# A change to a kernel

A Trainium2 kernel in raw Bass. Each change is traced through the code before it is run; then its result is given, and at the end why.

## The inputs

From the reference program:

~~~python
D_MODEL = 1024
BATCH = 1
SEQ = 256
DEPTH = 1
D_MIX = D_MODEL
ATTN_HEAD_DIM = 64
ATTN_HEADS = (D_MIX // 2) // ATTN_HEAD_DIM
ATTN_WIDTH = ATTN_HEADS * ATTN_HEAD_DIM
DILATED_PATTERNS = ((128, 1), (512, 4), (2048, 16))
ALIBI_MAX_BIAS = 8.0
HGRN_KEY_DIM = 128
HGRN_VAL_DIM = 128
HGRN_HEADS = (D_MIX - ATTN_WIDTH) // HGRN_VAL_DIM
HGRN_WIDTH = HGRN_HEADS * HGRN_VAL_DIM
HGRN_FDIM = HGRN_HEADS * HGRN_KEY_DIM
HGRN_CHUNK = 64
IN_SPLITS = (ATTN_WIDTH, ATTN_WIDTH, ATTN_WIDTH, HGRN_FDIM, HGRN_FDIM, HGRN_FDIM, HGRN_WIDTH, HGRN_WIDTH)
D_IN = 3 * ATTN_WIDTH + 3 * HGRN_FDIM + 2 * HGRN_WIDTH
N_EXPERTS = 16
CAPACITY_FACTOR = 2
D_FF_EXPERT = D_MODEL
NORM_EPS = 1e-6
NEG_INF = -1e30
HEAD_DIM = 64
D_RWKV = D_MODEL // 2
RWKV_HEADS = D_RWKV // HEAD_DIM
DECAY_LORA = 64
ICL_LORA = 64
GATE_LORA = 128
RWKV_GN_EPS = 64e-5
D_MOBA = D_MODEL // 2
MOBA_HEADS = D_MOBA // HEAD_DIM
MOBA_BLOCK = 256
MOBA_TOPK = 3
MOBA_Q_CHUNK = 32
D_SSM = D_MODEL // 2
def setup_inputs(seed=0):
    out = dict(first_inputs(seed))
    for name, value in second_inputs(seed + 1).items():
        if name != "x":
            out[name + "_2"] = value
    return out
def setup_inputs(seed=0):
    import zlib
    import numpy as np
    out = dict(_drawn_inputs(seed))
    spreads = {}
    factors = {'attn_q_norm_w': 5.498,
     'attn_k_norm_w': 5.786,
     'hgrn_lb_fwd': 4.572,
     'hgrn_lb_bwd': 6.532,
     'hgrn_out_norm_w': 3.288,
     'norm2_w': 2.838,
     'rwkv_w2_2': 5.016,
     'rwkv_a0_2': 8.0,
     'rwkv_k_k_2': 37.032,
     'rwkv_k_a_2': 5.346,
     'rwkv_ln_w_2': 34.56,
     'rwkv_ln_b_2': 64.0,
     'ssm_a_re_2': 200.0,
     'ssm_glu_b_2': 58.331,
     'gate_b_2': 4.498,
     'router_group_b_2': 19.154,
     'router_expert_b_2': 17.732,
     'ln2_b_2': 2.735,
     'ssm_a_im_2': 53.736,
     'ssm_b_re_2': 57.872,
     'ssm_b_im_2': 64.0,
     'ssm_c_re_2': 64.0,
     'ssm_c_im_2': 64.0,
     'ssm_log_dt_2': 46.176}
    for name, (base, spread) in spreads.items():
        noise = np.random.default_rng([zlib.crc32(name.encode()), seed]).standard_normal(out[name].shape)
        drawn = base * np.exp(spread * noise) if base else spread * noise
        out[name] = jnp.asarray(drawn.astype(out[name].dtype))
    for name, factor in factors.items():
        out[name] = (out[name] * factor).astype(out[name].dtype)
    return out
~~~

## The kernel

This version passes the check below. Parts that the changes do not touch are left out, as marked.

~~~python
from contextlib import ExitStack
import numpy as np
import concourse.bass as bass
from concourse import mybir
F32 = mybir.dt.float32
ALU = mybir.AluOpType
ACT = mybir.ActivationFunctionType
AXX = mybir.AxisListType.X
P = 128
SEQ = 256
NT = SEQ // P
DM = 1024
KD = DM // P
# ... lines 14 to 18 left out
NG, EPG = 4, 8
NSLOT = 2 * SEQ
ROOM = 64
# ... lines 22 to 26 left out
RMS_EPS, LN_EPS, GN_EPS = 1e-6, 1e-5, 64e-5
# ... lines 28 to 66 left out
ROW_VECTORS = [("out_norm_w", 128), ("router_b", 36), ("mu", 1536), ("w0", HW), ("a0", HW), ("k_k", HW),
               ("k_a", HW), ("r_k", HW), ("gn_w", HW), ("gn_b", HW), ("ln1_w", DM), ("ln1_b", DM),
               ("ln2_w", DM), ("ln2_b", DM)]
SHARED = {
# ... lines 71 to 76 left out
    "pu_out0": ("n1_rows", 2), "ssm_bT": ("n1_T", 4), "ssm_rotated": ("p1_out0", 6),
# ... lines 78 to 105 left out
class Stage:
    def __init__(self, tensor=None, vector=None, scalar=None, gpsimd=None, sync=None, done=None, held=(),
                 mag=None, v=None, y=None, parts=None):
        self.parts = parts
        self.tensor, self.vector, self.scalar, self.gpsimd, self.sync = tensor, vector, scalar, gpsimd, sync
        self.done, self.held, self.mag, self.v, self.y = done, held, mag, v, y
def in_parts(tensor, vector, scalar, **other):
# ... lines 113 to 117 left out
    return Stage(tensor=whole(tensor), vector=whole(vector), scalar=whole(scalar),
# ... lines 119 to 133 left out
class Columns:
    def __init__(self, tensor, start, end):
        self.tensor, self.free_list, self.held, self.log = tensor, [(start, end)], {}, {}
    def take(self, name, n, top=False):
        order = list(enumerate(self.free_list))
        for j, (a, b) in reversed(order) if top else order:
            if b - a >= n:
                a = b - n if top else a
                self.free_list[j] = (self.free_list[j][0], a) if top else (a + n, b)
                self.held[name] = self.log[name] = (a, a + n)
                return self.tensor[:, a:a + n]
        raise MemoryError(f"{name} {n} {self.free_list} {self.held}")
    def release(self, *names):
        for name in names:
            self.free_list.append(self.held.pop(name))
        merged = []
        for a, b in sorted(self.free_list):
            if merged and merged[-1][1] == a:
                merged[-1] = (merged[-1][0], b)
            elif a < b:
                merged.append((a, b))
        self.free_list = merged
# ... lines 156 to 159 left out
def two_blocks(nc, D, const_at, stop=99):
    ctx = ExitStack()
    sems = {}
    def inc(name):
        while name in SHARED:
            name = SHARED[name][0]
        if name not in sems:
            sems[name] = ctx.enter_context(nc.semaphore(name))
        return sems[name]
    def count(name, n):
        base, first = 0, name
        while name in SHARED:
            base += SHARED[name][1]
            name = SHARED[name][0]
        return inc(first), n + base
    with ctx:
# ... lines 176 to 179 left out
        cols = Columns(arena, SLOTS * UNIT, TOTAL)
# ... lines 181 to 191 left out
        vec_sb = cols.take("vec", n_vec)
        vec, a = {}, 0
        for name, n in COLUMN_VECTORS:
            vec[name] = vec_sb[:, a:a + n]
# ... lines 196 to 216 left out
        ident = const("ident")
        begin = ctx.enter_context(nc.sbuf_tensor("begin", [1, E2 + 8], mybir.dt.int32))
        x_sb = cols.take("x", NT * DM).rearrange("p (t d) -> p t d", t=NT)
        def bank(b, n=512):
            return psum[:, b, 0:n]
        def banks(b, n):
            return psum[:, b:b + n, :].rearrange("p b n -> p (b n)")
        class Chain:
            def __init__(self, eng, name):
                self.eng, self.name, self.n = eng, name, 0
            def __call__(self, ins):
                self.n += 1
                ins.then_inc(inc(self.name), 1)
# ... lines 230 to 266 left out
        def load_unit(sp, u, unit):
            src, k, n = unit
# ... lines 269 to 271 left out
            sp.dma_start(slot(u, k, n), src).then_inc(inc(f"slot_loaded{slot_number(u)}"), 16)
        def load_inputs(sp):
            sp.dma_start(x_sb, D["x"].rearrange("(t p) d -> p t d", p=P)).then_inc(inc("x_loaded"), 16)
            sp.dma_start(const_sb[:, 0:STAYS], D["consts"][:, 0:STAYS]).then_inc(inc("first_loaded"), 16)
            sp.dma_start(vec_sb, D["vectors"][:, 0:n_vec]).then_inc(inc("first_loaded"), 16)
            load_unit(sp, 0, first_units[0])
            sp.dma_start(const_sb[:, STAYS:], D["consts"][:, STAYS:n_const]).then_inc(inc("const_loaded"), 16)
            sp.dma_start(rows_a, row_source("out_norm_w", "router_b")).then_inc(inc("const_loaded"), 16)
            sp.dma_start(w_router.rearrange("p (k e) -> p k e", k=KD), D["w_router"].rearrange("k p e -> p k e"))\
# ... lines 281 to 328 stand in the diff
                the_chain["v"] = Chain(dve, "vector_step")
            return the_chain["v"]
        def achain(act):
            if "a" not in the_chain:
                the_chain["a"] = Chain(act, "scalar_step")
# ... lines 334 to 338 left out
        def project(tag, lhs, ready, jobs, lanes=2, v_copy=None, a_copy=None, after=(), places=(0, 1, 2, 3), by_k=None):
            n_places = len(places)
            v_copy = v_copy or (lambda dve, out, src: dve.tensor_copy(out, src))
            a_copy = a_copy or (lambda act, out, src: act.activation(out, src, ACT.Copy))
            def tensor(pe):
                pe.wait_ge(*count(*ready))
                for sem, n in after:
                    pe.wait_ge(*count(sem, n))
                finished = 0
                for j, (u, kind, sub, n, kt, out) in enumerate(jobs):
                    w = slot(u, kt, n)
                    unit_ready(pe, u)
                    if j >= n_places:
                        pe.wait_ge(*count(f"{tag}_out{(j - n_places) % lanes}", (j - n_places) // lanes + 1))
                    b = bank(places[j % n_places])
                    blocks = [(b[:, 0:n], None)] if kind == "tok" else \
                        [(b[:, e * SEQ:(e + 1) * SEQ], (2 * sub + e) * P) for e in range(2)]
                    for o, c in blocks:
                        for k in range(kt):
                            if by_k and j == 0 and c == 0 and k % 2 == 0:
                                pe.wait_ge(*count(*by_k(k)))
                            if kind == "tok":
                                mm = pe.matmul(o, lhs[:, k, sub * P:(sub + 1) * P], w[:, k, :],
                                               start=(k == 0), stop=(k == kt - 1))
                            else:
                                mm = pe.matmul(o, w[:, k, c:c + P], lhs[:, k, :],
                                               start=(k == 0), stop=(k == kt - 1))
                            if finished:
                                mm.then_inc(inc("units_used"), 1)
                                finished = 0
                            if kind == "tok" and k == kt // 2 - 1 or kind == "T" and k == kt - 1 and c // P % 2 == 0:
                                yield
                    mm.then_inc(inc(tag + "_product"), 1)
                    finished = j + 1 == len(jobs) or jobs[j + 1][0] != u
                    if j + 1 < len(jobs):
                        yield
                pe.wait_ge(*count(tag + "_product", len(jobs)))
                pe.sem_inc(inc("units_used"), 1)
            def copies(eng, lane, copy):
                for j, (u, kind, sub, n, kt, out) in enumerate(jobs):
                    if j % lanes == lane:
                        eng.wait_ge(*count(tag + "_product", j + 1))
                        b = bank(places[j % n_places])
                        src = b[:, 0:n] if kind == "tok" else b.rearrange("p (e s) -> p e s", e=2)
                        copy(eng, out, src).then_inc(inc(f"{tag}_out{lane}"), 1)
                        yield
            return in_parts(tensor, lambda dve: copies(dve, 0, v_copy), lambda act: copies(act, 1, a_copy),
# ... lines 386 to 396 stand in the diff
        jobs = [(3 + u, "tok", t, 512, KD, qkv[:, t, 512 * u:512 * u + 512]) for u in range(3) for t in range(NT)]
        proj1 = project("p1", hT, ("n1_T", KD // 2), jobs, after=[("hg_sigmoids", 6)], places=(3,), **by_scalar)
        jobs = [(6 + u, "tok", t, 512, KD, ig[:, t, 512 * u:512 * u + 512]) for u in range(2) for t in range(NT)]
        proj2 = project("p2", hT, ("n1_T", KD // 2), jobs, after=[*proj1.done, ("hg_low", 1)], places=(3, 2), **by_scalar)
        def attention_by_pairs(tag, src, inputs_done, out, mask, norm, qkT=None, banks_free=(), out_banks=(7, 7), second_free=()):
            if qkT is None:
# ... lines 403 to 409 left out
            qk = src[:, :, 0:2 * HW]
            if norm:
                sq, ms, sd = second_half, tiny(32), tiny(32)
# ... lines 413 to 416 left out
            def prepare(dve):
                step = vchain(dve)
                dve.wait_ge(*count(tag + "_squares", NT))
                step(dve.tensor_reduce(ms, sq.rearrange("p (h d) -> p h d", d=HD), AXX, ALU.add))
                dve.tensor_scalar(ms, ms, 1.0 / HD, RMS_EPS, ALU.mult, ALU.add).then_inc(inc(tag + "_ms"), 1)
                yield
                dve.wait_ge(*count(tag + "_sd", 1))
                step(dve.reciprocal(sd, sd))
                for t in range(NT):
                    v = qk[:, t].rearrange("p (h d) -> p h d", d=HD)
                    last = dve.tensor_tensor(v, v, along(sd[:, 16 * t:16 * t + 16], HD, 2), ALU.mult)
                    last.then_inc(inc(tag + "_rows"), 1)
                yield
                for j in range(4):
                    dve.wait_ge(*count(tag + "_turned", j + 1))
                    o, i = qkT[:, 2 * j:2 * j + 2], bank(4 + j).rearrange("p (e s) -> p e s", e=2)
                    w = vec["q_w"] if j < 2 else vec["k_w"]
                    dve.tensor_scalar(o, i, w, HD ** -0.5 if j < 2 else 1.0, ALU.mult, ALU.mult)\
                       .then_inc(inc(tag + "_T"), 1)
                yield
            def gpsimd(pool):
                pool.wait_ge(*count("p1_out0", 4))
                for t in range(NT):
                    pool.tensor_tensor(sq.rearrange("p (t c) -> p t c", t=NT)[:, t], qk[:, t], qk[:, t], ALU.mult)\
                        .then_inc(inc(tag + "_squares"), 1)
            def tensor(pe):
                if norm:
                    pe.wait_ge(*count(tag + "_rows", NT))
# ... lines 445 to 447 left out
                for j in range(4):
                    for c in (2 * j, 2 * j + 1):
                        for t in range(NT):
                            mm = pe.transpose(bank(4 + j)[:, (c % 2) * SEQ + t * P:(c % 2) * SEQ + (t + 1) * P],
                                              src[:, t, c * P:(c + 1) * P], ident)
                    mm.then_inc(inc(tag + "_turned"), 1)
                yield
                pe.wait_ge(*count(tag + "_T", 4))
# ... lines 456 to 465 left out
                def turn(h):
# ... lines 467 to 471 left out
                    for t in range(NT):
                        for k in range(NT):
                            mm = pe.transpose(bank(turned_banks[h % 2])[:, k * SEQ + t * P:k * SEQ + (t + 1) * P],
                                              sc[h % 4][:, t, k * P:(k + 1) * P], ident)
                    mm.then_inc(inc(tag + "_probs_turned"), 1)
                def weigh(p):
# ... lines 478 to 480 left out
                    for k in range(NT):
                        for e in range(2):
                            h = 2 * p + e
                            mm = pe.matmul(weighed(p)[64 * e:64 * e + 64], src[:, k, 2 * HW + h * HD:2 * HW + (h + 1) * HD],
# ... lines 485 to 504 left out
            def softmax(dve):
                step = vchain(dve)
# ... lines 507 to 517 left out
                def divide(h):
                    dve.wait_ge(*count(tag + "_exp", h + 1))
                    step(dve.reciprocal(rden[:, 2 * h:2 * h + 2], den[:, 2 * h:2 * h + 2]))
# ... lines 521 to 553 left out
            def vector(dve):
                if norm:
                    yield from prepare(dve)
                yield from softmax(dve)
            def exps(act):
                if norm:
                    act.wait_ge(*count(tag + "_ms", 1))
                    act.activation(sd, ms, ACT.Sqrt).then_inc(inc(tag + "_sd"), 1)
                else:
                    for j in range(4):
                        act.wait_ge(*count(tag + "_turned", j + 1))
                        act.activation(qkT[:, 2 * j:2 * j + 2], bank(4 + j).rearrange("p (e s) -> p e s", e=2), ACT.Copy,
                                       scale=HD ** -0.5 if j < 2 else 1.0).then_inc(inc(tag + "_T"), 1)
# ... lines 567 to 573 left out
                def exp(h):
                    act.wait_ge(*count(tag + "_max", h + 1))
                    for t in range(NT):
                        ins = act.activation(sc[h % 4][:, t], sc[h % 4][:, t], ACT.Exp, bias=nmax[:, 2 * h + t:2 * h + t + 1],
                                             accum_out=den[:, 2 * h + t:2 * h + t + 1])
                    ins.then_inc(inc(tag + "_exp"), 1)
# ... lines 580 to 600 left out
            if not norm:
                cols.release(tag + "qkT", tag + "odd", tag + "even")
# ... lines 603 to 606 left out
        def hgrn():
# ... lines 608 to 623 left out
            ms, sd = tiny(8), tiny(8)
            lbv = vec["lb"].rearrange("p (d r k) -> p d r k", d=2, r=2)
# ... lines 626 to 634 left out
                    dims.append([2 * n, size // (2 * n)])
                dims.append([n + 1024, 2])
                if n > 1:
                    dims.append([1, n])
                return bass.AP(tensor=ap2.tensor, offset=ap2.offset + t0, ap=dims)
# ... lines 640 to 646 stand in the diff
                        pe.wait_ge(*count("hg_raw_used", j - 3))
# ... lines 648 to 653 stand in the diff
                                mm.then_inc(inc("units_used"), 1)
                    mm.then_inc(inc("hg_projected"), 1)
                pe.wait_ge(*count("hg_projected", 6))
                pe.sem_inc(inc("units_used"), 1)
# ... lines 658 to 680 left out
            def outputs(act):
# ... lines 682 to 685 left out
                act.activation(sd, ms, ACT.Sqrt).then_inc(inc("hg_sd"), 1)
# ... lines 687 to 692 left out
            def bounds(dve):
                step = vchain(dve)
# ... lines 695 to 702 left out
                step(dve.reciprocal(lb_sum, lb_sum))
                dve.tensor_tensor(lb.rearrange("p (d k) -> p d k", d=2), e_view[:, :, 0], sv, ALU.mult)
                step(dve.tensor_tensor(rest.rearrange("p (d k) -> p d k", d=2), e_view[:, :, 1], sv, ALU.mult))
            def gates(dve):
                step = vchain(dve)
# ... lines 708 to 729 left out
            def levels(dve):
                step = vchain(dve)
# ... lines 732 to 756 left out
            def spots(dve):
                step = vchain(dve)
# ... lines 759 to 768 left out
            def rows(dve):
                step = vchain(dve)
# ... lines 771 to 776 left out
                dve.tensor_scalar(ms, ms, 1.0 / P, RMS_EPS, ALU.mult, ALU.add).then_inc(inc("hg_ms"), 1)
                yield
                dve.wait_ge(*count("hg_sd", 1))
                step(dve.reciprocal(sd, sd))
                step(dve.tensor_tensor(o_heads, o_heads, along(sd, P, 2), ALU.mult))
# ... lines 782 to 824 left out
            def products(pe):
# ... lines 826 to 837 left out
                for j in range(2):
                    for c in (2 * j, 2 * j + 1):
                        for t in range(NT):
                            mm = pe.transpose(bank(2 + j)[:, (c % 2) * SEQ + t * P:(c % 2) * SEQ + (t + 1) * P],
                                              o_sb[:, t, c * P:(c + 1) * P], ident)
                    mm.then_inc(inc("hg_turned"), 1)
                    yield
            return Stage(tensor=project_gates, parts=((level_products, products), (bounds, gates, levels, spots, rows),
                                                      (bounds_exp, sigmoids, pairs, outputs)))
        hgrn2 = hgrn()
        cols.release("hT", "qkv", "ig", "daqkT", "daodd", "daeven",
                     "hg_low", "hg_near", "hg_o", "hg_score")
        cols.release("mixT")
        h2 = rest_of_const.take("h2", NT * DM).rearrange("p (t d) -> p t d", t=NT)
# ... lines 852 to 864 left out
        def out_and_route():
            aff = tiny(NT * E1).rearrange("p (t e) -> p t e", t=NT)
            squares, ms, sd, rs = tiny(4), tiny(NT), tiny(NT), tiny(NT)
# ... lines 868 to 958 left out
            def take_other(dve, k):
                dve.wait_ge(*count("r_gathered", 2 + k + 1))
                dve.tensor_scalar(xin[:, FIRST:E1, k], bank(6 + k % 2)[:, 0:others].rearrange("p (e c) -> p e c", c=CAP),
                                  vec["norm2_w_by_four"][:, k:k + 1], None, ALU.mult).then_inc(inc("r_xin"), 1)
            def turn_gated(pe, n):
                src = (gated, crossed)[n // 2].rearrange("p (t c) -> p t c", t=NT)
# ... lines 965 to 976 left out
            def scalar(act):
# ... lines 978 to 981 left out
                def rows(t):
                    act.activation(h2[:, t], x_sb[:, t], ACT.Copy, scale=rs[:, t:t + 1]).then_inc(inc("n2_rows"), 1)
# ... lines 984 to 987 left out
                act.activation(sd, ms, ACT.Sqrt).then_inc(inc("n2_sd"), 1)
                act.wait_ge(*count("n2_rs", 1))
                for t in range(NT):
                    act.wait_ge(*count("r_max", t + 1))
                    ins = act.activation(aff[:, t], logits[t], ACT.Exp, scale=rs[:, t:t + 1], bias=nmax[:, t:t + 1],
                                         accum_out=total[:, t:t + 1])
                ins.then_inc(inc("r_exp"), 1)
                rows(0)
                rows(1)
            def weights_first(dve):
                dve.wait_ge(*count("router_loaded", 16))
                dve.tensor_tensor(wr, wr, along(vec["norm2_w"], E1, 2), ALU.mult).then_inc(inc("r_weighted"), 1)
            def vector(dve):
# ... lines 1001 to 1009 left out
                def highest(t):
# ... lines 1011 to 1013 left out
                    dve.tensor_tensor(nmax[:, t:t + 1], nmax[:, t:t + 1], rs[:, t:t + 1], ALU.mult).then_inc(inc("r_max"), 1)
# ... lines 1015 to 1022 left out
                dve.tensor_scalar(ms, ms, RMS_EPS, None, ALU.add).then_inc(inc("n2_ms"), 1)
# ... lines 1024 to 1026 left out
                dve.reciprocal(rs, sd).then_inc(inc("n2_rs"), 1)
# ... lines 1028 to 1073 left out
        def experts1():
# ... lines 1075 to 1082 left out
            def sync(sp):
                for e in range(E1):
                    for j, (name, half) in enumerate(weights):
# ... lines 1086 to 1094 left out
                        src = D[name][e, 512 * half:512 * half + 512, :].rearrange("(p k) n -> p k n", p=P)
                        if u < U_B2 - 1:
                            sp.dma_start(slot(u, 4, DM), src).then_inc(inc(f"slot_loaded{slot_number(u)}"), 16)
                        else:
                            sp.dma_start(slot(u, 4, DM)[:, 0:2], src[:, 0:2]).then_inc(inc(f"slot_loaded{slot_number(u)}"), 16)
                            sp.dma_start(slot(u, 4, DM)[:, 2:4], src[:, 2:4]).then_inc(inc("last_loaded"), 16)
# ... lines 1101 to 1179 left out
            def vector(dve):
                for e in range(E1):
                    dve.wait_ge(*count("e1_sigmoid", e + 1))
                    dve.tensor_tensor(hid, hid, gate_ps, ALU.mult).then_inc(inc("e1_silu"), 1)
                    dve.wait_ge(*count("e1_silu", e + 1))
                    dve.wait_ge(*count("e1_up", e + 1))
                    dve.tensor_tensor(hid, hid, up_ps, ALU.mult).then_inc(inc("e1_hid"), 1)
                    for k in beside.get(e, ()):
                        take_other(dve, k)
                    if e == 2:
                        gate_all(dve)
                    if e % 4 == 3:
                        dve.wait_ge(*count("e1_down", e + 1))
                        dve.tensor_copy(y_sb[:, 512:1024], y_ps[:, 512:1024]).then_inc(inc("e1_y1"), 1)
                        for j in range(4):
                            dve.wait_ge(*count("e1_combined", e - 3 + j + 1))
                            part = x_sb[:, j % 2, 512 * (j // 2):512 * (j // 2) + 512]
                            dve.tensor_tensor(part, part, bank(5 + j % 2), ALU.add).then_inc(inc("e1_added"), 1)
# ... lines 1198 to 1201 left out
        def ssm_setup():
# ... lines 1203 to 1210 left out
            def scalar(act):
                act.wait_ge(*count("first_loaded", 32))
                act.activation(v["dt"], vec["log_dt"], ACT.Exp).then_inc(inc("ssm_dt"), 1)
# ... lines 1214 to 1262 left out
        def ssm_tables():
# ... lines 1264 to 1269 left out
            def gpsimd(pool):
# ... lines 1271 to 1275 left out
                mul = lambda o, a, b: step(pool.tensor_tensor(o, a, b, ALU.mult))
# ... lines 1277 to 1332 left out
            def tensor(pe):
                for j in range(KD // 2):
                    pe.wait_ge(*count("e1_added", E1 - 2 + 2 * (j // 2)))
                    for k in (2 * j, 2 * j + 1):
                        for t in range(NT):
                            mm = pe.transpose(bank(j)[:, (k % 2) * SEQ + t * P:(k % 2) * SEQ + (t + 1) * P],
                                              x_sb[:, t, k * P:(k + 1) * P], ident)
                    mm.then_inc(inc("b2_turned"), 1)
            def vector(dve):
                for j in (0, 2):
                    dve.wait_ge(*count("b2_turned", j + 1))
                    dve.tensor_copy(x1T[:, 2 * j:2 * j + 2], bank(j).rearrange("p (k s) -> p k s", k=2))\
                       .then_inc(inc("b2_T"), 1)
# ... lines 1346 to 1479 left out
        def glu_gate():
            def scalar(act):
                for sem, n in glu_proj.done:
                    act.wait_ge(*count(sem, n))
                for c in range(4):
                    ins = act.activation(zg[:, 4 + c], zg[:, 4 + c], ACT.Sigmoid, bias=vec["glu_b"][:, 4 + c:5 + c])
                ins.then_inc(inc("glu_sigmoid"), 1)
            def vector(dve):
                for sem, n in glu_proj.done:
                    dve.wait_ge(*count(sem, n))
                dve.wait_ge(*count("glu_sigmoid", 1))
                for c in range(4):
                    ins = dve.scalar_tensor_tensor(ycT[:, c], zg[:, c], vec["glu_b"][:, c:c + 1], zg[:, 4 + c],
                                                   ALU.add, ALU.mult)
                ins.then_inc(inc("glu_out"), 1)
# ... lines 1495 to 1502 left out
        def copy_or_gate(act, out, src):
            if not isinstance(out, int):
                return act.activation(out, src, ACT.Copy)
            for e in range(2):
                ins = act.activation(gates[:, out + e], src[:, e], ACT.Sigmoid, bias=vec["gate_b"][:, out + e:out + e + 1])
# ... lines 1508 to 1511 left out
        def rwkv():
# ... lines 1513 to 1529 left out
            ms, sd, bonus, pc = tiny(16), tiny(16), tiny(16), tiny(16)
# ... lines 1531 to 1537 left out
            L = take("L", 1024).rearrange("p (t g s) -> p t g s", t=NT, g=HEADS)
# ... lines 1539 to 1553 left out
            def scalar(act):
# ... lines 1555 to 1572 left out
                act.activation(sd, ms, ACT.Sqrt).then_inc(inc("rw_sd"), 1)
# ... lines 1574 to 1596 left out
                act.activation(sd, ms, ACT.Sqrt).then_inc(inc("rw_gn_sd"), 1)
# ... lines 1598 to 1602 left out
            def tensor(pe):
# ... lines 1604 to 1629 left out
                for j in range(8):
                    src, half = (kk, r_, aa, k_)[j // 2], j % 2
# ... lines 1632 to 1639 left out
                for j in range(10):
# ... lines 1641 to 1643 left out
                    if j < 8:
                        src, t, par = (bT, kT)[j // 4], j // 2 % 2, j % 2
# ... lines 1646 to 1730 left out
            def vector(dve):
# ... lines 1732 to 1780 left out
                for j in range(8):
                    dve.wait_ge(*count("rw_turned", j + 1))
                    which, half = j // 2, j % 2
                    src = bank(2 + j % 4).rearrange("p (q s) -> p q s", q=2)
# ... lines 1785 to 1790 left out
                for j in range(10):
                    dve.wait_ge(*count("rw_products", j + 1))
                    b = bank(j % 6)
                    if j < 8:
                        out, t, par = (mB, mK)[j // 4], j // 2 % 2, j % 2
                        ins = TT(out[:, t, 4 * par:4 * par + 4], b.rearrange("p (g s) -> p g s", g=4), along(both, 4, 1), mul)
                    else:
                        par = j - 8
                        for t in range(NT):
                            ins = TT(L[:, t, 4 * par:4 * par + 4], b[:, 256 * t:256 * t + 256].rearrange("p (g s) -> p g s", g=4),
                                     along(after, 4, 1), mul)
                    ins.then_inc(inc("rw_products_out"), 1)
# ... lines 1803 to 1874 left out
        def merge():
            branches = ((2, ycT, ("glu_out", 1)), (0, yaT, ("rw_out", 2)), (1, ybT, ("mb_out", 3)))
            jobs = [(place, b, y, ready, j) for place, (b, y, ready) in enumerate(branches) for j in range(KD // 2)]
            def tensor(pe):
                pe.wait_ge(*count("rw_y", NCH))
                for i, (place, b, y, ready, j) in enumerate(jobs):
                    if j == 0:
                        unit_ready(pe, U_UP + place)
                        pe.wait_ge(*count(*ready))
                    if i >= 2:
                        pe.wait_ge(*count("mg_out", i - 1))
                    w = slot(U_UP + place, 4, DM)
                    for e in range(2):
                        d = 2 * j + e
                        for k in range(4):
                            if place == 2 and d == 0 and k == 3:
                                pe.wait_ge(*count("mb_out", 4))
                            mm = pe.matmul(bank(2 + i % 2)[:, e * SEQ:(e + 1) * SEQ], w[:, k, d * P:(d + 1) * P], y[:, k],
                                           start=(k == 0), stop=(k == 3))
                            if place and j == 0 and e == 0 and k == 0:
                                mm.then_inc(inc("units_used"), 1)
                        if e == 0:
                            yield
                    mm.then_inc(inc("mg_products"), 1)
                    if i + 1 < len(jobs):
                        yield
                pe.wait_ge(*count("mg_products", len(jobs)))
                pe.sem_inc(inc("units_used"), 1)
            def vector(dve):
                for sem, n in proj_gates_tail.done + proj_qkv2.done:
                    dve.wait_ge(*count(sem, n))
                g3 = gates.rearrange("p (b d) s -> p b d s", b=3)
                for i, (place, b, y, ready, j) in enumerate(jobs):
                    two_tiles = slice(2 * j, 2 * j + 2)
                    g = g3[:, b, two_tiles]
                    dve.wait_ge(*count("mg_products", i + 1))
                    dve.tensor_tensor(g, g, bank(2 + i % 2).rearrange("p (e s) -> p e s", e=2), ALU.mult)\
                       .then_inc(inc("mg_out"), 1)
                    dve.wait_ge(*count("mg_out", i + 1))
                    if place == 1:
                        dve.tensor_tensor(g, g, g3[:, 2, two_tiles], ALU.add).then_inc(inc("mg_two"), 1)
                    if place == 2:
                        dve.wait_ge(*count("mg_two", j + 1))
                        dve.tensor_tensor(mergedT[:, two_tiles], g, g3[:, 0, two_tiles], ALU.add).then_inc(inc("mg_T"), 1)
                    yield
# ... lines 1920 to 1927 left out
        def layer_norm(tag, ready, w, b):
            mean, ss, sd = tiny(NT), tiny(NT), tiny(NT)
            squares = cols.take(tag + "_squares", DM)
            def vector(dve):
                step = vchain(dve)
                dve.wait_ge(*count(*ready))
                step(dve.tensor_reduce(mean, x_sb, AXX, ALU.add))
                dve.tensor_scalar(mean, mean, -1.0 / DM, None, ALU.mult).then_inc(inc(tag + "_mean"), 1)
                dve.wait_ge(*count(tag + "_ss", NT))
                dve.tensor_scalar(ss, ss, 1.0 / DM, LN_EPS, ALU.mult, ALU.add).then_inc(inc(tag + "_var"), 1)
                dve.wait_ge(*count(tag + "_sd", 1))
                step(dve.reciprocal(sd, sd))
                for t in range(NT):
                    last = dve.tensor_scalar(x_sb[:, t], x_sb[:, t], mean[:, t:t + 1], sd[:, t:t + 1], ALU.add, ALU.mult)
                step(last)
                dve.wait_ge(*count("ln_rows_loaded", 80))
                step(dve.tensor_tensor(x_sb, x_sb, along(ln_rows[w], NT, 1), ALU.mult))
                dve.tensor_tensor(x_sb, x_sb, along(ln_rows[b], NT, 1), ALU.add).then_inc(inc(tag + "_out"), 1)
            def scalar(act):
# ... lines 1947 to 1952 left out
                act.activation(sd, ss, ACT.Sqrt).then_inc(inc(tag + "_sd"), 1)
# ... lines 1954 to 1962 left out
        def out_and_norm():
            ones = cols.take("o2_ones", P)
# ... lines 1965 to 1968 left out
            ms, sd, rs, shift, unread = tiny(NT), tiny(NT), tiny(NT), tiny(NT), tiny(1)
# ... lines 1970 to 2020 left out
            def scalar(act):
                act.activation(unread, ident[:, 0:1], ACT.Sqrt)
                for t in range(NT):
# ... lines 2024 to 2028 left out
                    act.activation(sd[:, t:t + 1], ms[:, t:t + 1], ACT.Sqrt).then_inc(inc("l1_sd"), 1)
# ... lines 2030 to 2080 left out
        def route2():
# ... lines 2082 to 2095 left out
            def tensor(pe):
                pe.wait_ge(*count("r2_chosen", 1))
                for t in range(NT):
                    mm = pe.transpose(bank(5)[0:E2, t * P:(t + 1) * P], er[:, t], ident)
                mm.then_inc(inc("r2_er_turned"), 1)
                pe.wait_ge(*count("r2_ranks", 1))
                how_many = rank[0:E2, SEQ - 1:SEQ]
                before = const("before_upto")[0:E2, 0:E2]
                pe.matmul(bank(6)[0:E2, 0:1], before, how_many, start=True, stop=True)
                pe.matmul(bank(6)[0:1, 32:32 + E2], how_many, before, start=True, stop=True)
                pe.matmul(bank(6)[0:1, 64:64 + E2], how_many, ident[0:E2, 0:E2], start=True, stop=True)\
                  .then_inc(inc("r2_before"), 1)
                pe.wait_ge(*count("r2_numbers", 1))
                for j, of in enumerate((ones_row, local)):
                    for t in range(NT):
                        mm = pe.transpose(bank(7)[:, (2 * j + t) * E2:(2 * j + t + 1) * E2], of[0:E2, t * P:(t + 1) * P],
                                          ident[0:E2, 0:E2])
                mm.then_inc(inc("r2_turned_back"), 1)
                pe.wait_ge(*count("r2_picks", 1))
                pe.wait_ge(*count("l1_rows", NT))
                for k in range(KD):
                    if k >= 4:
                        pe.wait_ge(*count("r2_sorted", k - 3))
                    for t in range(NT):
                        mm = pe.matmul(bank(k % 4), x3n[:, t].rearrange("p (q k) -> p k q", k=KD)[:, k], picks[:, t],
                                       start=(t == 0), stop=(t == NT - 1))
                    mm.then_inc(inc("r2_gathered"), 1)
            def scalar(act):
                act.wait_ge(*count("r2_gmax", 1))
                for t in range(NT):
                    ins = act.activation(eg[:, t], lg[:, t, 0:NG], ACT.Exp, bias=gmax[:, t:t + 1], accum_out=gsum[:, t:t + 1])
                ins.then_inc(inc("r2_group"), 1)
                act.wait_ge(*count("r2_emax", 1))
                for t in range(NT):
                    ins = act.activation(weight2[:, t], em[:, t], ACT.Exp, bias=emax[:, t:t + 1])
                ins.then_inc(inc("r2_exp"), 1)
# ... lines 2132 to 2212 left out
        class Finish:
# ... lines 2214 to 2224 left out
            def scalar(self, act):
                act.activation(self.unread, ident[:, 0:1], ACT.Sqrt)
                for t in range(NT):
                    act.wait_ge(*count("l2_var", t + 1))
                    act.activation(self.sd[:, t:t + 1], self.ms[:, t:t + 1], ACT.Sqrt).then_inc(inc("l2_sd"), 1)
            def rows(self, dve):
                step = vchain(dve)
                dve.wait_ge(*count("ln_rows_loaded", 80))
                for t in range(NT):
                    dve.wait_ge(*count("l2_sd", t + 1))
                    step(dve.reciprocal(self.rs[:, t:t + 1], self.sd[:, t:t + 1]))
                    for n in range(2):
                        c = slice(512 * n, 512 * n + 512)
                        dve.scalar_tensor_tensor(x_sb[:, t, c], bank(2 * t + n), self.mean_var[t][:, 0:1], ln_rows["ln2_w"][:, c],
                                                 ALU.subtract, ALU.mult).then_inc(inc("l2_scaled"), 1)
                        dve.wait_ge(*count("l2_scaled", 2 * t + n + 1))
                        dve.scalar_tensor_tensor(x_sb[:, t, c], x_sb[:, t, c], self.rs[:, t:t + 1], ln_rows["ln2_b"][:, c],
                                                 ALU.mult, ALU.add).then_inc(inc("l2_out"), 1)
        finish = Finish()
        def experts2():
# ... lines 2245 to 2253 left out
            y_sb = cols.take("m2_y", DM)
            in_ps, turned_ps, y_ps = bank(4), bank(5), banks(6, 2)
            def load(sp, q, pair):
                for b, e in ((2 * q, 2 * pair), (2 * q + 1, 2 * pair + 1)):
                    for j, name in enumerate(("expert_w_gate_2", "expert_w_up_2")):
                        src = D[name][bass.ds(e, 1)].rearrange("o d n -> (o d) n")
                        sp.dma_start(buf[b][:, 2048 * j:2048 * (j + 1)], src.rearrange("(p k) n -> p (k n)", p=P))\
                          .then_inc(inc(f"m2_in_loaded{q}"), 16)
            def load_down(sp, q, pair):
                for b, e in ((2 * q, 2 * pair), (2 * q + 1, 2 * pair + 1)):
                    src = D["expert_w_down_2"][bass.ds(e, 1)].rearrange("o d n -> (o d) n")
                    sp.dma_start(buf[b][:, 4096:6144], src.rearrange("(p k) n -> p (k n)", p=P)).then_inc(inc(f"m2_down_loaded{q}"), 16)
# ... lines 2266 to 2294 left out
            def tensor(pe):
                pe.wait_ge(*count("r2_done", 1))
                pe.wait_ge(*count("r2_sorted", KD))
                for j in range(4):
                    pe.matmul(bank(j), residual, x_sb[:, j // 2, 512 * (j % 2):512 * (j % 2 + 1)], start=True, stop=False)
                def loop(subs):
# ... lines 2301 to 2313 left out
                    def body(g, last):
                        for u in range(R):
# ... lines 2316 to 2319 left out
                            for f in range(2):
                                pe.transpose(turned_ps[:, f * P:(f + 1) * P], by_two[:, f], ident)
                            for t in range(NT):
                                mm = pe.transpose(turned_ps[:, (2 + t) * P:(3 + t) * P], picked[u % 2][:, t * P:(t + 1) * P], ident)
# ... lines 2324 to 2349 left out
            def scalar(act):
# ... lines 2351 to 2353 left out
                def loop(subs):
                    R = 2 * subs
                    def take_tokens(g, u):
                        pair, sub, q = place_of(g, u, subs)
                        for h in range(2):
                            at = act.value_load(begin[:, bass.ds(pair * 2 + h, 1)], min_val=0, max_val=NSLOT)
                            ins = act.activation(tokens[u % 2][:, :, ROOM * h:ROOM * (h + 1)],
                                                 sorted_T[:, :, bass.ds(at + ROOM * sub, ROOM)], ACT.Copy)
                        ins.then_inc(inc("m2_tokens"), 1)
# ... lines 2363 to 2381 left out
            def vector(dve):
                def loop(subs):
                    R = 2 * subs
                    step = vchain(dve)
# ... lines 2386 to 2418 left out
            cols.release("m2_y")
            return Stage(tensor=tensor, vector=vector, scalar=scalar, sync=sync)
        moe2 = experts2()
        def store(sp):
            for t in range(NT):
                for n in range(2):
                    c = slice(512 * n, 512 * n + 512)
                    sp.wait_ge(*count("l2_out", 2 * t + n + 1))
                    sp.dma_start(D["out"][t * P:(t + 1) * P, c], x_sb[:, t, c]).then_inc(inc("out_stored"), 16)
# ... lines 2428 to 2430 left out
        def _(sp):
            load_inputs(sp)
            moe1.sync(sp)
            load_block2(sp)
            moe2.sync(sp)
# ... lines 2436 to 2442 stand in the diff
            take_turns(pe, "aaaa" + "hh" + "ta" + "ta" + "ta" + "ta" + "tt" + "txt" + "hh" + "txtx" + "txtx" + "ttxt" + "xt",
                       a=proj2.parts[0], t=attention1.parts[0], h=hgrn_products, x=routing.parts[5])
            routing.tensor(pe)
            moe1.tensor(pe)
# ... lines 2447 to 2453 left out
                       g=lambda pe: beside_rwkv, r=rwkv7.parts[0], t=attention2.parts[0], m=merged.parts[0])
            out_norm2.tensor(pe)
            routing2.tensor(pe)
            moe2.tensor(pe)
# ... lines 2458 to 2464 stand in the diff
            gates(dve)
            heads1 = attention1.parts[1](dve)
            take_turns(dve, "lllllll" + "l" + "t" + "l" + "t", l=levels, t=lambda dve: (next(heads1) for _ in range(2)))
            spots(dve)
# ... lines 2469 to 2484 left out
        def _(act):
            norm1.scalar(act)
# ... lines 2487 to 2524 left out
def kernel(**inputs):
# ... lines 2526 to 2535 left out
    vectors = {
        "norm1_w": column(a("norm1_w")[0], 8), "norm2_w": column(a("norm2_w")[0], 8),
# ... lines 2538 to 2575 left out
    D = {n: nc.dram_tensor("in_" + n, v.shape, F32, kind="ExternalInput").ap() for n, v in arrays.items()}
    D["out"] = nc.dram_tensor("out", (SEQ, DM), F32, kind="ExternalOutput").ap()
    two_blocks(nc, D, const_at)
    r = run_bass_kernel_spmd(nc, [{"in_" + n: v for n, v in arrays.items()}], core_ids=[0])
    return r.results[0]["out"].reshape(1, SEQ, DM)
~~~

## The check

Each version is built for the chip and then run in the instruction-level simulator with its race detector on. The run must end, and the outputs must be finite and agree with the reference within bounds. A version can fail by a data race, a semaphore race, a deadlock, NaN or inf, wrong values, a read of memory that it has not written, or a refusal by the build. The simulator fills memory that was never written with NaN and refuses most reads of bytes that still belong to an earlier tile. The race detector takes semaphore waits and drains, with what follows from them, as order. Queue order serves between TensorE's matmuls and transposes, except in the row-tile case below; on another engine it does not order a compute instruction's write after an earlier compute instruction's read, whatever the distance. It also counts as data races, when nothing orders them, two engines on one PSUM bank and 32-partition quadrant, reads included; two matmuls from different row tiles of one tiling mode into one bank and quadrant; and two Pool instructions in which different Q7 cores both read or both write the same 16 partitions, the cores being counted from each operand's start partition. A wait on an engine's compute instruction covers its earlier compute instructions. Most reads of SBUF or PSUM bytes last written under another tensor's name are refused, padding included.

## Change 1, to the kernel above

~~~diff
--- before.py
+++ after.py
@@ -281,48 +281,51 @@
               .then_inc(inc("router_loaded"), 16)
             for u, unit in enumerate(first_units[1:], 1):
                 load_unit(sp, u, unit)
-        def rms_rows(tag, src, ready, out, scratch):
+        def norm_turned(tag, src, out, weight, scratch, ones, diagonal, spread):
             ss, sd, rs = tiny(2), tiny(2), tiny(2)
             def scalar(act):
-                act.wait_ge(*count(*ready))
+                act.wait_ge(*count(tag + "_ones", 1))
+                act.activation(sd, ones[:, 0:2], ACT.Sqrt).then_inc(inc(tag + "_root_ready"), 1)
+                act.wait_ge(*count(tag + "_root_ready", 1))
+                act.wait_ge(*count("x_loaded", 16))
                 for t in range(NT):
                     act.activation(scratch, src[:, t], ACT.Square, accum_out=ss[:, t:t + 1])\
                        .then_inc(inc(tag + "_squares"), 1)
                     act.wait_ge(*count(tag + "_squares", t + 1))
                 act.wait_ge(*count(tag + "_ms", 1))
                 act.activation(sd, rs, ACT.Sqrt).then_inc(inc(tag + "_sd"), 1)
-            def vector(dve):
-                dve.wait_ge(*count(tag + "_squares", NT))
-                dve.tensor_scalar(rs, ss, 1.0 / DM, RMS_EPS, ALU.mult, ALU.add).then_inc(inc(tag + "_ms"), 1)
-                dve.wait_ge(*count(tag + "_sd", 1))
-                dve.wait_ge(*count(*ready))
-                vchain(dve)(dve.reciprocal(rs, sd))
-                for t in range(NT):
-                    dve.tensor_scalar(out[:, t], src[:, t], rs[:, t:t + 1], None, ALU.mult)\
-                       .then_inc(inc(tag + "_rows"), 1)
-            return Stage(scalar=scalar, vector=vector)
-        def transpose_rows(tag, src, out, ready, weight=None):
             def tensor(pe):
                 pe.wait_ge(*count("first_loaded", 32))
-                pe.wait_ge(*count(*ready))
+                pe.wait_ge(*count("x_loaded", 16))
                 for j in range(KD // 2):
                     for k in (2 * j, 2 * j + 1):
                         for t in range(NT):
                             mm = pe.transpose(bank(j)[:, (k % 2) * SEQ + t * P:(k % 2) * SEQ + (t + 1) * P],
                                               src[:, t, k * P:(k + 1) * P], ident)
                     mm.then_inc(inc(tag + "_turned"), 1)
+                pe.wait_ge(*count(tag + "_rows", NT))
+                pe.matmul(bank(7, SEQ), ones, diagonal, start=True, stop=True).then_inc(inc(tag + "_spread"), 1)
             def vector(dve):
+                step = vchain(dve)
+                dve.memset(ones, 1.0).then_inc(inc(tag + "_ones"), 1)
                 dve.wait_ge(*count("first_loaded", 32))
+                dve.wait_ge(*count(tag + "_squares", NT))
+                dve.wait_ge(*count(tag + "_root_ready", 1))
+                dve.tensor_scalar(rs, ss, 1.0 / DM, RMS_EPS, ALU.mult, ALU.add).then_inc(inc(tag + "_ms"), 1)
+                dve.wait_ge(*count(tag + "_sd", 1))
+                step(dve.reciprocal(rs, sd))
+                for t in range(NT):
+                    dve.tensor_scalar(diagonal[:, t * P:(t + 1) * P], ident, rs[:, t:t + 1], None, ALU.mult)\
+                       .then_inc(inc(tag + "_rows"), 1)
+                dve.wait_ge(*count(tag + "_spread", 1))
+                step(dve.tensor_copy(spread, bank(7, SEQ)))
                 for j in range(KD // 2):
                     dve.wait_ge(*count(tag + "_turned", j + 1))
                     for k in (2 * j, 2 * j + 1):
-                        src_ps = bank(j)[:, (k % 2) * SEQ:(k % 2 + 1) * SEQ]
-                        if weight is None:
-                            ins = dve.tensor_copy(out[:, k], src_ps)
-                        else:
-                            ins = dve.tensor_scalar(out[:, k], src_ps, weight[:, k:k + 1], None, ALU.mult)
-                    ins.then_inc(inc(tag + "_T"), 1)
-            return Stage(tensor=tensor, vector=vector)
+                        last = dve.scalar_tensor_tensor(out[:, k], bank(j)[:, (k % 2) * SEQ:(k % 2 + 1) * SEQ], weight[:, k:k + 1],
+                                                        spread, ALU.mult, ALU.mult)
+                    last.then_inc(inc(tag + "_T"), 1)
+            return Stage(tensor=tensor, vector=vector, scalar=scalar)
         the_chain = {}
         def vchain(dve):
             if "v" not in the_chain:
@@ -386,11 +389,10 @@
                          done=[(f"{tag}_out{n}", (len(jobs) + lanes - 1 - n) // lanes) for n in range(lanes)])
         mixT = cols.take("mixT", KD * SEQ).rearrange("p (k s) -> p k s", k=KD)
         hT = cols.take("hT", KD * SEQ).rearrange("p (k s) -> p k s", k=KD)
-        xn = cols.take("xn", NT * DM).rearrange("p (t d) -> p t d", t=NT)
         scratch = cols.take("scratch", DM)
-        norm1 = rms_rows("n1", x_sb, ("x_loaded", 16), xn, scratch)
-        turn1 = transpose_rows("n1", xn, hT, ("n1_rows", NT), vec["norm1_w"])
-        cols.release("xn", "scratch")
+        norm1 = norm_turned("n1", x_sb, hT, vec["norm1_w"], scratch, cols.take("n1_ones", P), cols.take("n1_diagonal", SEQ),
+                            cols.take("n1_spread", SEQ))
+        cols.release("scratch", "n1_ones", "n1_diagonal", "n1_spread")
         qkv = cols.take("qkv", NT * 3 * HW).rearrange("p (t c) -> p t c", t=NT)
         ig = cols.take("ig", NT * 2 * HW).rearrange("p (t c) -> p t c", t=NT)
         by_scalar = dict(lanes=1, v_copy=lambda act, out, src: act.activation(out, src, ACT.Copy))
@@ -640,7 +642,6 @@
             def raw(j):
                 return bank(j % 4)
             def project_gates(pe):
-                pe.wait_ge(*count("n1_T", KD // 2))
                 for j in range(6):
                     unit_ready(pe, j // 2)
                     if j >= 4:
@@ -648,6 +649,8 @@
                     for e in range(2):
                         c = (2 * (j % 2) + e) * P
                         for k in range(KD):
+                            if j == 0 and e == 0 and k % 2 == 0:
+                                pe.wait_ge(*count("n1_T", k // 2 + 1))
                             mm = pe.matmul(raw(j)[:, e * SEQ:(e + 1) * SEQ], slot(j // 2, KD, 512)[:, k, c:c + P], hT[:, k],
                                            start=(k == 0), stop=(k == KD - 1))
                             if j in (2, 4) and e == 0 and k == 0:
@@ -2436,7 +2439,7 @@
             store(sp)
         @block.tensor
         def _(pe):
-            turn1.tensor(pe)
+            norm1.tensor(pe)
             hgrn2.tensor(pe)
             level_products, hgrn_products = hgrn2.parts[0]
             take_turns(pe, "pppp" + "llp" * 8, p=proj1.parts[0], l=level_products)
@@ -2458,7 +2461,6 @@
         @block.vector
         def _(dve):
             norm1.vector(dve)
-            turn1.vector(dve)
             ssm_par.vector(dve)
             bounds, gates, levels, spots, hgrn_rows = hgrn2.parts[1]
             bounds(dve)
~~~

### Trace

1. Hunks in order.
   - Lines 281–328: `rms_rows` and `transpose_rows` become one `norm_turned`. It keeps tiny `ss, sd, rs` and adds buffers `ones` [128,128], `diagonal` [128,256] and `spread` [128,256], bank 7, and semaphores `n1_ones`, `n1_root_ready`, `n1_spread`. `n1_rows` now counts diagonal halves.
   - Lines 386–396: `xn` (2048 columns) goes. `scratch` 1024 stays, and 128 + 256 + 256 columns are taken and released at once.
   - Lines 640–653: the `n1_T` >= 4 wait in `project_gates` becomes four waits inside the first accumulation.
   - Lines 2436 and 2458: the separate `turn1` calls on PE and DVE go.

2. Arithmetic. The old path scaled rows by rs, transposed them, then multiplied by weight. The new path transposes raw x, so `bank(j)` holds x^T for k = 2j, 2j+1, tokens along the free axis. A per-token factor must therefore run along columns. `diagonal[:, t*P + c]` = ident[p,c]·rs[p,t]. The matmul with `ones` as lhsT gives out[m, t*128+c] = sum over p of ident[p,c]·rs[p,t] = rs[c,t], equal on every m. Column t*128+c of the bank is token c of tile t, the same order as the transposes write. The result is (x^T·weight)·rs, the old value up to rounding.

3. Start of the three engines: can they block each other? DVE issues `memset(ones)`, increment `n1_ones` = 1, before any wait. ACT waits for 1, takes Sqrt of `ones[:, 0:2]` into `sd`, and sets `n1_root_ready` = 1. ACT then waits for `x_loaded` 16, and squares t=0 and t=1 bring `n1_squares` to 2. DVE passes `first_loaded` 32, `n1_squares` 2, `n1_root_ready` 1, writes `rs`, and sets `n1_ms` = 1. ACT roots `rs` into `sd`, `n1_sd` = 1. DVE takes the reciprocal, then writes two diagonals, `n1_rows` = 2. PE finished its 16 transposes without needing DVE, then meets `n1_rows` 2 and sets `n1_spread` = 1. DVE copies and goes on. The chain has no cycle.

4. Hazards on the tiny tiles. `sd` is written twice by ACT, and `act.wait_ge(*count(tag + "_root_ready", 1))` stands between them. `scratch` is written twice, with the `n1_squares` t+1 wait between. `rs` is written by DVE, read by ACT, then rewritten by DVE after `n1_sd` 1, which follows ACT's read. The reciprocal passes through `step`; the body of `Chain.__call__` after its increment is left out, but the removed code used the same call before a per-partition scalar read of `rs`. The Trainium skill's VectorE page warns that such a read is stale without a wait, so the order rests on that unseen part of the chain, used likewise at `step(dve.reciprocal(sd, sd))` before its reader elsewhere. `tensor_copy` into `spread` goes through the same chain before the eight readers.

5. PE's matmul reads `ones` and `diagonal`. `n1_rows` 2 is an increment of the last diagonal write; a wait on a DVE instruction covers its earlier ones, the memset included. `ident` is covered for DVE by `first_loaded` 32, as is `weight` from `vec_sb`. All 128 rows and 256 columns of `diagonal` are written, so no NaN enters the sum: the off-diagonal entries are 0·rs.

6. Removed waits. The old DVE wait on `x_loaded` protected its read of `src`; the new DVE code does not read x, and `n1_squares` carries the load's order anyway. PE's wait on `n1_rows` before the transposes protected `xn`; the transposes now read `x_sb` and have `x_loaded` 16 instead. ACT keeps its own.

7. Operand rules. `scalar_tensor_tensor` takes one PSUM tensor (`bank(j)`), a [P,1] SBUF scalar and one SBUF tensor (`spread`). The limit of one PSUM tensor input is respected, and all operands start at partition 0. Argument order matches the `zg` call. The matmul output is 256 fp32 in one bank. ACT reading SBUF `ones` is ordinary.

8. PSUM banks. PE writes 0 to 3 in turn while DVE has not begun reading; each DVE read waits for `n1_turned` j+1, and PE's later banks are different ones. Bank 7 has one writer, then DVE's read after `n1_spread`. A later bank 7 writer on PE comes after the `n1_T` waits, which follow DVE's copy.

9. Does the earlier start of `project_gates` hit DVE's reads? For j=0, `raw(0)` is bank 0. At e=0, k=0 the wait is `n1_T` >= 1: DVE has finished both reads of bank 0 and both writes `hT[:, 0]`, `hT[:, 1]`. At k=2 the value is 2, k=4 needs 3, k=6 needs 4. While k=0..5 run, DVE reads banks 1, 2, 3 and PE writes only bank 0, so no bank is shared. For e=1 and j=1 (bank 1), value 4 has been met. At j=5 all of that is long past. Each increment sits on the odd k of its pair, so both tiles are covered.

10. Semaphore aliases. `SHARED` places `pu_out0` on `n1_rows` with base 2 and `ssm_bT` on `n1_T` with base 4. The new code makes 2 `n1_rows` and 4 `n1_T` increments, matching. Could an alias increment meet the new small waits? Those belong to later stages; PE's waits of 1 to 4 precede its later work. The increments of `ssm_bT` are in left-out lines, but the old wait for 4 stood at the same point on PE. Three new names are opened; the total against the 256 on the core, of which some are reserved, cannot be formed from the printed lines.

11. Memory reuse. The n1 buffers need 1664 columns where 3072 stood, and `qkv` takes 3072 after the release. With one free block it covers them all. `qkv` is first written by ACT copies after `p1_product`, and PE started that projection behind `n1_T` 4, which follows every read of `ones`, `diagonal` and `spread`. ACT's own earlier reads of `ones` and writes of `scratch` precede `n1_root_ready` and `n1_squares`, both in that chain. Use of `xn` or the removed helpers in left-out lines is not shown.

12. Forecast. No printed line yields a fault. The riskiest new access is PE's write to bank 0 at `n1_T` 1 while DVE still works on banks 1 to 3; it is closed by the j=0-only wait `count("n1_T", k // 2 + 1)`, with 4 met before bank 1 is touched. Residual doubt lies in the semaphore total and unseen uses of removed names. The version should pass.

Verdict before the run: it passes the check (chance of passing: 88 in 100).

### Result

The version passed the check.

## Why change 1 passed

A near version deadlocked:

~~~text
DeadlockException: Deadlock detected!
simulate(): machine quiescent with 36 timeline(s) still parked — deadlock:
  core 0 I-286: parked on SemWait { wait: SyncWait { sync_type: semaphore, id: 107, ant_name: Some("units_used"), wait_mode: sem_ge_imm, wait_value: Some(108), wait_reg: None }, receive_overhead_ns: 0 }
  core 0 I-2937: parked on SemWait { wait: SyncWait { sync_type: semaphore, id: 134, ant_name: Some("n1_rows"), wait_mode: sem_ge_imm, wait_value: Some(3), wait_reg: None }, receive_overhead_ns: 12 }
[cut]
~~~

From that version to this one:

~~~diff
--- before.py
+++ after.py
@@ -304,5 +304,5 @@
                                               src[:, t, k * P:(k + 1) * P], ident)
                     mm.then_inc(inc(tag + "_turned"), 1)
-                pe.wait_ge(*count(tag + "_rows", 1))
+                pe.wait_ge(*count(tag + "_rows", NT))
                 pe.matmul(bank(7, SEQ), ones, diagonal, start=True, stop=True).then_inc(inc(tag + "_spread"), 1)
             def vector(dve):
@@ -316,6 +316,6 @@
                 step(dve.reciprocal(rs, sd))
                 for t in range(NT):
-                    last = dve.tensor_scalar(diagonal[:, t * P:(t + 1) * P], ident, rs[:, t:t + 1], None, ALU.mult)
-                last.then_inc(inc(tag + "_rows"), 1)
+                    dve.tensor_scalar(diagonal[:, t * P:(t + 1) * P], ident, rs[:, t:t + 1], None, ALU.mult)\
+                       .then_inc(inc(tag + "_rows"), 1)
                 dve.wait_ge(*count(tag + "_spread", 1))
                 step(dve.tensor_copy(spread, bank(7, SEQ)))
~~~

The place most easily broken is the count of `n1_rows`, because another name shares that semaphore. `"pu_out0": ("n1_rows", 2)` in `SHARED` makes `count("pu_out0", n)` wait for n + 2. The norm must therefore leave `n1_rows` at exactly 2. In this version each of the two diagonal writes carries `.then_inc(inc(tag + "_rows"), 1)`, so the base of 2 is met, and PE waits for `NT` = 2 before its matmul.

The near version incremented once, after the loop, and had PE wait for 1. Locally that was consistent, so the norm itself could finish. The later `pu_out0` wait for 1 became 3, and the semaphore stood one short. The message shows this: I-2937 is parked on `n1_rows` with `wait_value: Some(3)`, which is 1 + 2. That the missing increment holds back this wait follows from the lines that differ. The other wait printed of the 36 parked, I-286 on `units_used` for 108, is likely a consequence, as the message names no cause for it.

The deciding rule comes from the code: `count` adds the fixed base in `SHARED`, whatever number of increments is really made.

On a chip. No chip run of this version is shown, and a pass in the simulator leaves that open.

The trace in hindsight. The forecast was right. Step 10 decided it: it took the base of 2 for `pu_out0` and the base of 4 for `ssm_bT` and matched them against 2 and 4 increments. Recounted: `NT` = 2 diagonal writes, `KD // 2` = 4 increments of `n1_T`.

Step 4 rested on the left-out rest of `Chain.__call__`, and step 11 on left-out allocations and on which engine runs the `p1` copies. The result settles the doubts about the semaphore total and about unseen uses of removed names.

To carry over. When a change moves or merges increments on a semaphore that other names share through a fixed base, count its increments against that base, besides checking the waits nearby.
